# S5 layer and latent attention layer with adaptive modulation and feed-forwards

A Trainium2 kernel in Tile, and a series of changes to it. Each change is traced through the code, then its result is given.

The kernel keeps the activations transposed in `xT` and runs an S5 block with a gated projection, a feed-forward, latent attention and a second feed-forward. The layers' dense projections go through `mm3`, which forms each from three TensorE matmuls on high and low halves, while ScalarE and VectorE split operands, normalise and add residuals. Large operands sit at fixed offsets of a shared arena through `at`, and weights pass through the rings `raw`, `wh` and `wl`. Side work such as the adaptive-modulation products of `ada_jobs` is traced between matmuls by a modelled clock (`tick`, `later`, `spread_out`). The order in which accesses are traced decides which data each read sees, and the framework derives the waits from it.

## The inputs

The reference program's inputs, by name, type and shape:

~~~text
x: float32 [1, 512, 1024]
c: float32 [1, 1024]
positions: int32 [1, 512]
ada_w: float32 [2, 1024, 6144]
ada_b: float32 [2, 6144]
norm1_g: float32 [2, 1024]
norm2_g: float32 [2, 1024]
ffn_w_gate: float32 [2, 1024, 2816]
ffn_w_up: float32 [2, 1024, 2816]
ffn_w_down: float32 [2, 2816, 1024]
s5_lam_re: float32 [1, 64, 64]
s5_lam_im: float32 [1, 64, 64]
s5_log_dt: float32 [1, 64]
s5_b_re: float32 [1, 64, 64, 16]
s5_b_im: float32 [1, 64, 64, 16]
s5_c_re: float32 [1, 64, 16, 64]
s5_c_im: float32 [1, 64, 16, 64]
s5_d: float32 [1, 1024]
s5_w_glu: float32 [1, 1024, 1024]
s5_b_glu: float32 [1, 1024]
kv_ada_w: float32 [1024, 2048]
kv_ada_b: float32 [2048]
kv_norm_g: float32 [1024]
w_kv_a: float32 [1024, 288]
kv_a_norm_g: float32 [256]
w_kv_b: float32 [256, 2048]
k_nope_norm_g: float32 [64]
k_rope_norm_g: float32 [32]
mla_w_dq: float32 [1, 1024, 256]
mla_q_norm_g: float32 [1, 256]
mla_w_uq: float32 [1, 256, 1536]
mla_q_nope_norm_g: float32 [1, 64]
mla_q_rope_norm_g: float32 [1, 32]
mla_w_o: float32 [1, 1024, 1024]
~~~

## The kernel

This version passes the check below. Parts that the changes do not touch are left out, as marked.

~~~python
import heapq
import itertools
from contextlib import ExitStack
import numpy as np
import concourse.bass as bass
import concourse.tile as tile
from concourse import mybir
from concourse.masks import make_identity
F32 = mybir.dt.float32
F32R = mybir.dt.float32r
I32 = mybir.dt.int32
AF = mybir.ActivationFunctionType
ALU = mybir.AluOpType
AX = mybir.AxisListType
P = 128
D = 1024
S = 512
F = 2816
KT = D // P
FT = F // P
H = 16
NOPE = 64
ROPE = 32
VD = 64
QK = NOPE + ROPE
EPS = 1e-6
SCALE = float(np.float32(1.0 / np.sqrt(QK)))
MAGIC = 12582912.0
NEG = -1e30
SIN_C = [1.0, -1.66666666e-01, 8.33333188e-03, -1.98409588e-04, 2.75255616e-06, -2.38893151e-08]
COS_C = [1.0, -0.5, 4.16666651e-02, -1.38888676e-03, 2.47998825e-05, -2.71811842e-07]
EXP_C = [1.0, 0.5, 1.66666667e-01, 4.16666667e-02, 8.33333333e-03, 1.38888889e-03, 1.98412698e-04]
ARENA = 128
class Scratch:
    def __init__(self, trunk, kb):
        self.trunk, self.kb, self.tiles = trunk, kb, {}
    def tile(self, shape, dt, tag, name=None):
        if tag not in self.tiles:
            self.tiles[tag] = self.trunk.at(self.kb, shape, dt)
            self.kb += -(-4 * int(np.prod(shape[1:])) // 32) / 32
        return self.tiles[tag]
class Trunk:
    def __init__(self, ctx, tc, io, out, dbg=None):
# ... lines 44 to 51 left out
        self.const = ctx.enter_context(tc.tile_pool(name="const", bufs=1))
        self.ring = ctx.enter_context(tc.tile_pool(name="ring", bufs=3))
        self.tmp = ctx.enter_context(tc.tile_pool(name="tmp", bufs=2))
        self.psum = None
        self.banks(ps=2, pb=2, tb=3, ac=1)
        self.xT = self.const.tile([P, KT, S], F32, tag="xT", name="xT")
        self.ctx = ctx
    def name(self, s):
        self.n += 1
        return f"{s}_{self.n}"
    def banks(self, **split):
        if self.psum:
            self.psum.__exit__(None, None, None)
        self.split_ = split
        self.psum = self.tc.tile_pool(name=self.name("psum"), bufs=1, space=bass.MemoryType.PSUM, reuse_waits="tile")
        self.psum_ = self.psum.__enter__()
    def traced(self):
        return self.nc.cur_bb.bb.instructions[-1]
# ... lines 70 to 76 left out
    def ps(self, tag="ps"):
        return self.psum_.tile([P, 512], F32, tag=tag, name=self.name(tag), bufs=self.split_[tag])
    def at(self, kb, shape, dt=F32):
        key = (kb, tuple(shape), str(dt))
        if key not in self.placed:
            nm = f"a{int(kb)}"
            self.placed[key] = self.nc.alloc_sbuf_tensor_at(self.name(nm), list(shape), dt,
                                                            offset=self.base + int(kb * 1024)).ap()
        return self.placed[key]
    def tiles(self, kb, n, dt=F32R):
        return [self.at(kb + 2 * k, [P, S], dt) for k in range(n)]
    def tick(self, us):
        self.clock += us
        while self.due and self.due[0][0] <= self.clock:
            heapq.heappop(self.due)[2]()
    def later(self, us, fn):
        heapq.heappush(self.due, (self.clock + us, next(self.order), fn))
    def chain(self, steps):
        left = list(steps)
        def go():
            left.pop(0)[1]()
            if left:
                self.later(left[0][0], go)
        self.later(left[0][0], go)
        return left
    def settle(self, left, n=0):
        while len(left) > n:
            self.clock = max(self.clock, self.due[0][0])
            heapq.heappop(self.due)[2]()
    def transpose(self, out, in_, ident):
        self.nc.tensor.transpose(out=out, in_=in_, identity=ident)
        self.tick(0.107)
    def cst(self, shape, dt=F32, name="c"):
        nm = self.name(name)
        return self.const.tile(shape, dt, tag=nm, name=nm)
    def dump(self, key, ap):
        if key in self.dbg:
            self.nc.sync.dma_start(out=self.dbg[key], in_=ap)
    def mul(self, eng, out, a, b):
        return eng.tensor_tensor(out=out, in0=a, in1=b, op=ALU.mult)
    def add(self, eng, out, a, b):
        eng.tensor_tensor(out=out, in0=a, in1=b, op=ALU.add)
    def sub(self, eng, out, a, b):
        eng.tensor_tensor(out=out, in0=a, in1=b, op=ALU.subtract)
    def poly(self, eng, out, x, coefs):
        eng.tensor_scalar(out=out, in0=x, scalar1=coefs[-1], scalar2=None, op0=ALU.mult)
        for c in reversed(coefs[1:-1]):
            eng.scalar_tensor_tensor(out=out, in0=out, scalar=c, in1=x, op0=ALU.add, op1=ALU.mult)
        eng.tensor_scalar(out=out, in0=out, scalar1=coefs[0], scalar2=None, op0=ALU.add)
    def expm1(self, pool, x, n, want_exp=True):
        v = self.nc.vector
        it = iter(range(9))
        t = lambda dt=F32: pool.tile([P, n], dt, tag=f"e{next(it)}", name=self.name("e"))
# ... lines 130 to 143 left out
    def sincos(self, pool, ang, n):
        v = self.nc.vector
        it = iter(range(9))
        t = lambda: pool.tile([P, n], F32, tag=f"sc{next(it)}", name=self.name("t"))
# ... lines 148 to 163 left out
    def rsqrt(self, pool, ss, n, inv_d, tag):
        v = self.nc.vector
        var = pool.tile([P, n], F32, tag=tag + "v", name=self.name("var"))
        sh = pool.tile([P, n], I32, tag=tag + "s", name=self.name("sh"))
        y = pool.tile([P, n], I32, tag=tag + "y", name=self.name("y"))
        t = pool.tile([P, n], F32, tag=tag + "t", name=self.name("t"))
# ... lines 170 to 200 left out
    def vectors(self, pool):
        nc, io = self.nc, self.io
        rows = pool.tile([P, P], F32, tag="rows_a", name="rows_a")
        at = 0
        for key, n in (("norm1_g", 16), ("norm2_g", 16), ("kv_norm_g", 8), ("s5_b_glu", 8), ("kv_a_norm_g", 2), ("mla_q_norm_g", 2)):
            ap = io[key]
            src = ap.rearrange("(r p) -> r p", p=P) if len(ap.shape) == 1 else ap.rearrange("l (r p) -> (l r) p", p=P)
            nc.scalar.dma_start(out=rows[at:at + n], in_=src)
            at += n
        rows_b = pool.tile([P, P], F32, tag="rows_b", name="rows_b")
# ... lines 211 to 222 left out
    def ada_rows(self, jobs, place):
        nc, v = self.nc, self.nc.vector
        tiles, self.put_off = {}, []
        def load(n, k):
            src, col0, _ = jobs[n]
            tiles[n, k] = place(n, k)
            nc.sync.dma_start(out=tiles[n, k], in_=src[k * P:(k + 1) * P, col0:col0 + 1024])
        def pair(n, i):
            if i == 0:
                self.rows_acc = self.ps("ac")
            ks = (2 * i, 2 * i + 1)
            ws = [tiles.pop((n, k)) for k in ks]
            last = None
            for j in (3, 2, 1, 0):
# ... lines 237 to 239 left out
        def close(at):
            row = self.tmp.tile([P, 512], F32, tag="t1", name=self.name("adrow"))
# ... lines 242 to 253 left out
        steps = []
        for n, (_, _, at) in enumerate(jobs):
            steps += [lambda n=n, i=i: pair(n, i) for i in range(4)]
            steps.append(lambda at=at: close(at))
        return load, steps
    def ada_jobs(self, jobs, w, new, ahead=3):
        nc, v = self.nc, self.nc.vector
        loads = [(src[k * P:(k + 1) * P, col0:col0 + n * P], n) for src, col0, at, n in jobs for k in range(KT)]
        tiles, ends = [], []
        def load():
            if loads:
                src, n = loads.pop(0)
                tiles.append(w(n))
                nc.sync.dma_start(out=tiles[-1], in_=src)
        def product(at, n, k):
            x = tiles.pop(0)
            if k == 0:
                self.acc_ = new(n)
            acc = self.acc_
            if k == 0:
                v.tensor_scalar(out=acc, in0=x, scalar1=self.csil[:, 0:1], scalar2=None, op0=ALU.mult)
            else:
                v.scalar_tensor_tensor(out=acc, in0=x, scalar=self.csil[:, k:k + 1], in1=acc, op0=ALU.mult, op1=ALU.add)
            load()
            if k == KT - 1:
                for a in range(0, n, 4):
                    t = self.tmp.tile([P, 16, 32], F32, tag="t1", name=self.name("at"))
                    v.transpose(out=t.rearrange("a b c -> a (b c)"), in_=acc[:, a * P:(a + 4) * P])
                    if not ends:
                        self.part_ = self.const.tile([P, 8, 4], F32, tag="part", name=self.name("part"), bufs=2)
                    o = at + a - (ends[0] if ends else at)
                    v.tensor_reduce(out=self.part_[:, o:o + 4].rearrange("a m b -> a (m b)"), in_=t, axis=AX.X, op=ALU.add)
                    ends.append(at + a)
                if len(ends) == 2:
                    self.later(3.0, flush)
        def flush():
            if not ends:
                return
            lo, n = ends[0], 4 * len(ends)
            ends.clear()
            pt = self.ps("st")[:, 0:n]
            with self.tc.issue_after(self.last_mm):
                for b in range(4):
                    nc.tensor.matmul(pt[32 * b:32 * b + 32], lhsT=self.fold, rhs=self.part_[:, 0:n, b], start=True, stop=True)
            self.add(v, self.mod[:, lo:lo + n], pt, self.adab[:, lo:lo + n])
        for _ in range(ahead):
            yield load
        for _, _, at, n in jobs:
            for k in range(KT):
                yield lambda at=at, n=n, k=k: product(at, n, k)
        yield flush
    def turned(self, x, half, t, u):
        g = self.nc.gpsimd
        both = lambda a: a.unsqueeze(1).to_broadcast([P, 2, 32])
        self.mul(g, t, x, x)
        self.add(g, u, t[:, 0], t[:, 1])
        self.mul(g, u, u, half)
        self.sub(g, u, half, u)
        self.mul(g, t, x, both(u))
        self.add(g, x, x, t)
# ... lines 314 to 325 left out
    def s5(self, ada):
# ... lines 327 to 329 left out
        with ExitStack() as es:
            sp = es.enter_context(tc.tile_pool(name="s5c", bufs=1))
            early = Scratch(self, W0 + 24)
            wait = lambda ins: tc.issue_after(ins.ins)
            t32 = lambda nm: early.tile([P, 32], F32, tag=nm)
            lam = early.tile([96, P], F32, tag="lam", name="lam")
            nc.sync.dma_start(out=lam[0:32].rearrange("a (b n) -> a b n", b=2),
                              in_=io["s5_lam_re"].rearrange("o (b a) n -> a (o b) n", b=2))
            nc.sync.dma_start(out=lam[32:64].rearrange("a (b n) -> a b n", b=2),
                              in_=io["s5_lam_im"].rearrange("o (b a) n -> a (o b) n", b=2))
            ldt = sp.tile([96, 2], F32, tag="ldt", name="ldt")
            nc.sync.dma_start(out=ldt[64:96], in_=io["s5_log_dt"].rearrange("o (b a) -> a (o b)", b=2))
            braw = self.at(U0, [32, 2, 2, 1024])
            nc.sync.dma_start(out=braw[:, 0], in_=io["s5_b_re"].rearrange("o (b a) n p -> a (o b) (n p)", b=2))
            nc.sync.dma_start(out=braw[:, 1], in_=io["s5_b_im"].rearrange("o (b a) n p -> a (o b) (n p)", b=2))
            craw = self.at(V0, [P, 2, 2, 4, 64])
            for i, key in enumerate(("s5_c_re", "s5_c_im")):
                nc.sync.dma_start(out=craw[:, i], in_=io[key].rearrange("o (b t a) p n -> (o a p) b t n", b=2, t=4))
            xj = self.at(X0, [P, 8, 512])
            xv = io["x"].rearrange("o (c j) (h f) -> h (o c) j f", j=8, h=2)
            for h in range(2):
                nc.sync.dma_start(out=xj[h * 64:(h + 1) * 64], in_=xv[h])
            def place(n, k):
                if k % 4 < 3 and (n > 1 or k < 4):
                    return self.ring.tile([P, 1024], F32, tag="raw", name=self.name("adaw"), bufs=3)
                if k % 4 == 3 and (n > 1 or k < 4):
                    return sp.tile([P, 1024], F32, tag="adaw", name=self.name("adaw"))
# ... lines 357 to 374 left out
            lt = early.tile([P, 96], F32, tag="lt", name="lt")
# ... lines 376 to 403 left out
            pw = sp.tile([P, 9, 2, 32], F32, tag="pw", name="pw")
            pw_r, pw_i = pw[:, :, 0], pw[:, :, 1]
            pw_s, pw_d = (sp.tile([P, 9, 32], F32, tag=n, name=n) for n in ("pw_s", "pw_d"))
# ... lines 407 to 424 left out
            pt = lambda n: [early.tile([P, 4, 2, 32], F32, tag=n + i) for i in "12"]
# ... lines 426 to 448 left out
            sel = sp.tile([P, 2, 2], F32, tag="sel", name="sel")
# ... lines 450 to 454 left out
            r8 = sp.tile([P, 32], F32, tag="r8", name="r8")
# ... lines 456 to 458 left out
            rr = [sp.tile([P, 8, 64], F32, tag=f"rr{i}", name=f"rr{i}") for i in range(2)]
# ... lines 460 to 463 left out
            one, far = (sp.tile([P, 9, 2, 32], F32, tag=n, name=n) for n in ("one", "far"))
            early.kb = V0 + 24
            tmp2, gt = [early.tile([P, 2, 32], F32, tag=n) for n in ("g1", "g2")], pt("gt")
            x = one[:, 1]
            a = early.tile([P, 2, 32], F32, tag="cs")
# ... lines 469 to 479 left out
            tn = lambda n: sp.tile([P, 9, 32], F32, tag=n, name=n)
# ... lines 481 to 493 left out
            turns = [[sp.tile([P, 8, 64], F32, tag=t, name=t) for t in ("tc", "ts")],
                     *([self.at(X0 + kb + 2 * i, [P, 8, 64]) for i in range(2)] for kb in (8, 4))]
            def tables(q):
# ... lines 497 to 502 left out
                k1, k2 = (self.tmp.tile([P, 8, 64], F32, tag="t0", name=self.name("k")) for _ in range(2))
# ... lines 504 to 517 left out
            ss = early.tile([P, 8], F32, tag="ss", name="ss")
            for r in range(8):
                junk = self.tmp.tile([P, 512], F32, tag="t1", name=self.name("junk"))
                nc.scalar.activation(out=junk, in_=xj[:, r], func=AF.Square, accum_out=ss[:, r:r + 1])
            pair = early.tile([P, P], F32, tag="pair", name="pair")
# ... lines 523 to 534 left out
            drow = early.tile([8, 4, 2, 16], F32, tag="drow", name="drow")
# ... lines 536 to 539 left out
            eye = early.tile([P, 16], F32, tag="eye", name="eye")
            v.tensor_reduce(out=eye, in_=self.ident.rearrange("k (a p) -> k p a", p=16), axis=AX.X, op=ALU.add)
            dsk = sp.tile([P, 8, 16], F32, tag="dsk", name="dsk")
# ... lines 543 to 545 left out
            dp = es.enter_context(tc.tile_pool(name="s5d", bufs=1, space=bass.MemoryType.DRAM))
            kk = [self.at(X0 + 2 * i, [P, 2, 15, 16]) for i in range(2)]
            tt = [sp.tile([P, 8, 2, 8, 16], F32, tag="tt", name="tt")] + [self.at(W0 + 8 * q, [P, 8, 2, 8, 16]) for q in range(1, 4)]
            def kernels(q):
                k = kk[q % 2]
                if q < 2:
                    nc.scalar.activation(out=k[:, :, 0:7].rearrange("a h w c -> a h (w c)"), func=AF.Copy, scale=0.0,
                                         in_=self.ones[:, 0:112].unsqueeze(1).to_broadcast([P, 2, 112]))
                pk = self.ps()
                for h in range(2):
                    for n, (i, m) in enumerate(((0, 0), (0, 1), (1, 0), (1, 2))):
                        for j in range(4):
                            nc.tensor.matmul(pk[j * 32:j * 32 + 32, h * P:(h + 1) * P], lhsT=bd[:, q, i, h * 4 + j],
                                             rhs=vv[q][:, m, h * 4 + j].rearrange("a r p -> a (r p)"), start=(n == 0), stop=False)
                    nc.tensor.matmul(pk[:, h * P:h * P + 16], lhsT=self.ident, rhs=dsk[:, q * 2 + h], start=False, stop=True)
                nc.scalar.copy(out=k[:, :, 7:15].rearrange("a h r p -> a h (r p)"), in_=pk[:, 0:256].rearrange("a (h x) -> a h x", h=2))
                kd = dp.tile([8, 2, 16, 15, 16], F32, tag=f"kd{q}", name=f"kd{q}")
                nc.sync.dma_start(out=kd.rearrange("(h j) b p w c -> (j b p) h (w c)", h=2), in_=k.rearrange("a h w c -> a h (w c)"))
                for r in range(8):
                    nc.sync.dma_start(out=tt[q][r * 16:(r + 1) * 16].rearrange("p g b i c -> p (g b) (i c)"),
                                      in_=kd[:, :, :, r:r + 8].rearrange("g b p w c -> p (g b) (w c)"))
            spread = tt[0].rearrange("a g b i c -> a (g b i c)")[:, 0:1024].rearrange("a (l r p) -> a l r p", l=8, r=8)
# ... lines 568 to 570 left out
            for q in range(8):
# ... lines 572 to 581 left out
                for i in range(2):
                    pq = self.ps()
                    for j in range(4):
                        done = nc.tensor.transpose(out=pq[:, j * P:(j + 1) * P], in_=k[:, i, j].rearrange("a r p -> a (r p)"),
                                                   identity=self.ident)
                    copied = nc.scalar.copy(out=ww[q // 2][:, i, here].rearrange("a g n -> a (g n)"), in_=pq)
                with wait(done), tc.issue_after(mapped):
                    if q in (0, 2, 3, 4, 5, 6):
                        step()
                with wait(copied):
                    nc.scalar.activation(out=xn[:, :, 7 - q], in_=xj[:, q].rearrange("a (g p) -> a g p", p=16), func=AF.Copy,
                                         scale=rs[:, q:q + 1])
                with wait(done), wait(copied):
                    residual(q // 2, q % 2)
            with wait(turn):
# ... lines 597 to 599 left out
            mc = sp.tile([P, 2, 8], F32, tag="mc", name="mc")
# ... lines 601 to 606 left out
            sgu = sp.tile([P, 2, 32, 2], F32, tag="sgu", name="sgu")
# ... lines 608 to 611 left out
            def inputs(q):
                pu = self.ps("ad" if q % 3 else "ps")
                for j in range(4):
                    nc.tensor.transpose(out=pu[:, j * P:(j + 1) * P], in_=xn[:, q * 4 + j].rearrange("a r p -> a (r p)"),
                                        identity=self.ident)
                us = u[:, q * 4:(q + 1) * 4].rearrange("a g b c -> a (g b) c")
                mv = [sgu[:, i, q * 4:(q + 1) * 4].rearrange("a g b -> a (g b)").unsqueeze(2).to_broadcast([P, 8, 64])
                      for i in range(2)]
                if q in (2, 3, 5, 6, 7):
                    for j in range(8):
                        gb = [sgu[:, i, q * 4 + j // 2, j % 2:j % 2 + 1] for i in range(2)]
                        nc.scalar.activation(out=us[:, j], in_=pu[:, j * 64:(j + 1) * 64], func=AF.Identity, scale=gb[1], bias=gb[0])
                else:
                    self.mul(v, us, pu.rearrange("a (g c) -> a g c", c=64), mv[1])
                    self.add(v, us, us, mv[0])
            self.banks(zz=4, ps=1, ad=2, ac=1)
            sb = [self.at(W0 + 4 * i, [P, 2, 8, 64]) for i in range(2)]
            zs = {}
            def sums(q):
                zs[q] = [self.ps("zz") for _ in range(2)]
                for i in range(2):
                    for j in range(8):
                        for b in range(2):
                            nc.tensor.matmul(zs[q][i][b * 64:(b + 1) * 64, j * 64:(j + 1) * 64], lhsT=ww[q][:, i, j, b * 64:(b + 1) * 64],
                                             rhs=u[:, q * 8 + j, b], start=True, stop=True)
                nc.scalar.copy(out=rr[q % 2][:, :, 1:64], in_=r8[:, q * 8:q * 8 + 8].unsqueeze(2).to_broadcast([P, 8, 63]))
            def turned(q, back):
                z_r, z_i = (t.rearrange("a (g c) -> a g c", c=64) for t in zs[q])
                tc_, ts_ = turns[q % 3]
                m = [self.tmp.tile([P, 8, 64], F32, tag="t1", name=self.name("m")) for _ in range(2)]
                self.mul(v, m[0], z_i, ts_)
                self.mul(v, m[1], z_r, ts_)
                self.mul(v, z_r, z_r, tc_)
                self.mul(v, z_i, z_i, tc_)
                if not back:
                    self.add(v, z_r, z_r, m[0])
                    self.sub(v, z_i, z_i, m[1])
                    return
                s = sb[q % 2]
                if q < 2:
                    v.memset(s[:, :, :, 0:1], 0.0)
                was = slice(0, 63)
                self.sub(v, s[:, 0, :, 1:64], z_r[:, :, was], m[0][:, :, was])
                self.s5_last = v.scalar_tensor_tensor(out=s[:, 1, :, 1:64], in0=z_i[:, :, was], scalar=-1.0, in1=m[1][:, :, was],
                                                      op0=ALU.mult, op1=ALU.subtract)
            def scan(q):
                for t in zs[q]:
                    v.tensor_tensor_scan(out=t, data0=rr[q % 2].rearrange("a g c -> a (g c)"), data1=t, initial=0.0,
                                         op0=ALU.mult, op1=ALU.add)
# ... lines 661 to 691 left out
            def behind(fn, q):
                nonlocal turn
                with wait(turn):
                    turn = fn(q)
# ... lines 696 to 700 left out
            pair()
            do(kernels, 0)
            do(inputs, 2)
            do(inputs, 3)
# ... lines 705 to 765 left out
    def wsplit(self, shape, src, dst=None):
        nc = self.nc
        raw = self.ring.tile(shape, F32, tag="raw", name=self.name("raw"), bufs=3)
        wh, wl = dst or [self.wring.tile(shape, F32R, tag=t, name=self.name(t)) for t in ("wh", "wl")]
# ... lines 770 to 774 left out
    def wblock(self, w, k0, nk, m0, mw=P, dst=None):
        return self.wsplit([P, nk, mw], w[k0 * P:(k0 + nk) * P, m0:m0 + mw].rearrange("(k p) m -> p k m", p=P), dst)
    def mm3(self, out, lhs, rhs, start, stop):
        mm = self.nc.tensor.matmul
        mm(out, lhsT=lhs[0], rhs=rhs[0], start=start, stop=False)
        mm(out, lhsT=lhs[0], rhs=rhs[1], start=False, stop=False)
        self.last_mm = mm(out, lhsT=lhs[1], rhs=rhs[0], start=False, stop=stop).ins
        self.tick(3 * max(0.107, rhs[0].shape[-1] * 0.000422))
    def split(self, hi, lo, src):
        self.nc.scalar.copy(out=hi, in_=src)
        self.nc.vector.tensor_tensor(out=lo, in0=src, in1=hi.bitcast(F32), op=ALU.subtract)
    def product(self, out, blocks, act, sl):
        at, n = 0, sum(b[0].shape[1] for b in blocks)
        for wh, wl in blocks:
            for k in range(wh.shape[1]):
                hi, lo = act(at)
                self.mm3(out, (wh[:, k], wl[:, k]), (hi[:, sl], lo[:, sl]), at == 0, at == n - 1)
                at += 1
    HALVES = (slice(0, 256), slice(256, 512))
    ALL = slice(0, 512)
    def square(self, m, sl):
        nc = self.nc
        n = sl.stop - sl.start
        if m == 0:
            if sl.start == 0:
                self.sums = self.tmp.tile([P, S], F32, tag="sums", name=self.name("sums"), bufs=1)
            nc.scalar.activation(out=self.sums[:, sl], in_=self.xT[:, m, sl], func=AF.Square)
            return
        sq = self.tmp.tile([P, n], F32, tag="t1", name=self.name("sq"))
        nc.scalar.activation(out=sq, in_=self.xT[:, m, sl], func=AF.Square)
        self.add(nc.vector, self.sums[:, sl], self.sums[:, sl], sq)
    def norm(self, sl, parts):
# ... lines 807 to 810 left out
        def rms():
# ... lines 812 to 817 left out
            st["diag"] = self.tmp.tile([P, n, P], F32, tag="diag", name=self.name("diag"), bufs=1)
            for t in range(n):
                nc.vector.tensor_scalar(out=st["diag"][:, t], in0=self.ident, scalar1=r[:, t:t + 1], scalar2=None, op0=ALU.mult)
        def spread():
            st["rb"] = st["ps"][:, 0:w]
            nc.tensor.matmul(st["rb"], lhsT=self.ones, rhs=st["diag"].rearrange("a t p -> a (t p)"), start=True, stop=True)
        return self.chain([(1.7, rms), (3.1, spread)] + [(0.3 if i == 0 else 0.68, lambda f=f: f(st["rb"])) for i, f in enumerate(parts)])
    def gain(self, g, scale):
        t = self.cst([P, 8], name="sg")
        self.nc.vector.scalar_tensor_tensor(out=t, in0=scale, scalar=1.0, in1=g, op0=ALU.add, op1=ALU.mult)
        return t
    def modulate(self, sg, shift, hi, lo, sl):
        nc, v = self.nc, self.nc.vector
        def part(k, rb):
            t = self.tmp.tile([P, sl.stop - sl.start], F32, tag="t0", name=self.name("xs"))
            v.scalar_tensor_tensor(out=t, in0=self.xT[:, k, sl], scalar=sg[:, k:k + 1], in1=rb, op0=ALU.mult, op1=ALU.mult)
            nc.scalar.activation(out=hi[k][:, sl], in_=t, func=AF.Identity, bias=shift[:, k:k + 1])
            self.last_mod = v.scalar_tensor_tensor(out=lo[k][:, sl], in0=t, scalar=shift[:, k:k + 1], in1=hi[k][:, sl].bitcast(F32),
                                                   op0=ALU.add, op1=ALU.subtract).ins
        return [lambda rb, k=k: part(k, rb) for k in range(KT)]
    def residual(self, m, src, gate, sl):
        self.nc.vector.scalar_tensor_tensor(out=self.xT[:, m, sl], in0=src, scalar=gate[:, m:m + 1], in1=self.xT[:, m, sl],
                                            op0=ALU.mult, op1=ALU.add)
    def outputs(self, blocks, act, done, tail, between):
        for m in range(KT - tail):
            pt = self.ps()
            self.product(pt, blocks(m), act, self.ALL)
            done(m, pt, self.ALL)
        last = [(m, self.ps()) for m in range(KT - tail, KT)]
        for h, sl in enumerate(self.HALVES):
            for m, pt in last:
                self.product(pt[:, sl], blocks(m), act, sl)
                done(m, pt[:, sl], sl)
            between(h)
    def spread_out(self, steps, start, every, gate):
        steps = iter(steps)
        def one():
            step = next(steps, None)
            if step:
                with ExitStack() as es:
                    for ins in gate():
                        es.enter_context(self.tc.issue_after(ins))
                    step()
            return step
        def more():
            if one():
                self.later(every, more)
        def rest():
            while one():
                pass
        self.later(start, more)
        return rest
    def glu(self, between):
        nc = self.nc
        hi, lo = self.tiles(0, KT), self.tiles(16, KT)
        order = [0, 4, 1, 5, 2, 6, 3, 7]
        with self.tc.issue_after(self.s5_last.ins):
            for k in order:
                self.split(hi[k], lo[k], self.gel[:, k])
        gate = self.mod[:, 16:24]
        def done(m, pt, sl):
            t = self.tmp.tile([P, sl.stop - sl.start], F32, tag="t0", name=self.name("sg"))
            nc.scalar.activation(out=t, in_=pt, func=AF.Sigmoid, bias=self.bglu[:, m:m + 1])
            nc.vector.tensor_tensor(out=t, in0=t, in1=self.gel[:, m, sl], op=ALU.mult)
            self.residual(m, t, gate, sl)
            self.square(m, sl)
        def blocks(m):
            dst = [self.at(32 + 8 * m + 4 * i, [P, KT, P], F32R) for i in range(2)] if m < 2 else None
            return [self.wblock(self.io["s5_w_glu"][0], 0, KT, m * P, P, dst)]
        self.outputs(blocks, lambda k: (hi[k], lo[k]), done, 6, between)
    PLACES = ((48, 64, 0, 80), (0, 16, 32, 76))
    def ffn_in(self, l):
        o = l * 48
        hi, lo = (self.tiles(kb, KT) for kb in self.PLACES[l][0:2])
        sg = []
        def part(h):
            if not sg:
                sg.append(self.gain(self.n2g[:, l * 8:(l + 1) * 8], self.mod[:, o + 32:o + 40]))
            sl = self.HALVES[h]
            self.norms[h] = self.norm(sl, self.modulate(sg[0], self.mod[:, o + 24:o + 32], hi, lo, sl))
        return part
    def spare(self, l, i):
        return [self.at((32, 104)[l] + 8 * i + 4 * j, [P, KT, P], F32R) for j in range(2)]
    def ffn(self, l, done, between, extra=()):
        nc, io = self.nc, self.io
        hi, lo, ah, al = (self.tiles(kb, n) for kb, n in zip(self.PLACES[l], (KT, KT, FT, FT)))
        act = lambda k: (hi[k], lo[k])
        rest = self.spread_out(extra, 34.0, 1.8, lambda: (self.last_raw, self.last_mod))
        def after(h):
            if h == 0:
                rest()
            between(h)
        first = range(3)
        for ms in [first] + [(m,) for m in range(len(first), FT)]:
            m0 = ms[0]
            bl = [[self.wblock(io[w][l], 0, KT, m * P, P, self.spare(l, i) if m == 2 else None)
                   for i, w in enumerate(("ffn_w_gate", "ffn_w_up"))] for m in ms]
            pp = [[self.ps(), self.ps()] for m in ms]
            for h, sl in enumerate(self.HALVES if m0 == 0 else (self.ALL,)):
                if m0 == 0:
                    self.settle(self.norms[h])
                for i in range(len(ms)):
                    for b, pt in zip(bl[i], pp[i]):
                        self.product(pt[:, sl], [b], act, sl)
            for i, m in enumerate(ms):
                t = self.tmp.tile([P, S], F32, tag="t0", name=self.name("si"))
                nc.scalar.activation(out=t, in_=pp[i][0], func=AF.Silu)
                nc.vector.tensor_tensor(out=t, in0=t, in1=pp[i][1], op=ALU.mult)
                self.split(ah[m], al[m], t)
        blocks = lambda m: [self.wblock(io["ffn_w_down"][l], k0, nk, m * P) for k0, nk in ((0, 8), (8, 8), (16, 6))]
        gate = self.mod[:, l * 48 + 40:l * 48 + 48]
        def fin(m, pt, sl):
            self.residual(m, pt, gate, sl)
            done(m, sl)
        self.outputs(blocks, lambda k: (ah[k], al[k]), fin, 2 if l else 3, after)
    def emit_out(self, m, sl):
        self.later(1.5, lambda: self.emit(m, sl))
    def emit(self, m, sl):
        nc = self.nc
# ... lines 937 to 942 left out
        o = self.tmp.tile([P, w // P, P], F32, tag="t1", name=self.name("o"))
        nc.scalar.copy(out=o.rearrange("a t p -> a (t p)"), in_=pt[:, 0:w])
        nc.sync.dma_start(out=self.out[0, sl, m * P:(m + 1) * P].rearrange("(t p) f -> p t f", p=P), in_=o)
    def rope_tables(self, pool):
        nc, io, v = self.nc, self.io, self.nc.vector
        pi = pool.tile([4, P], I32, tag="pi", name="pi")
        nc.sync.dma_start(out=pi, in_=io["positions"].rearrange("o (t p) -> (o t) p", p=P))
        rows = pool.tile([4, P], F32, tag="rows", name="rows")
        v.tensor_copy(out=rows, in_=pi)
        pt = self.ps("st")
        self.transpose(pt[:, 0:4], rows, self.ident[0:4, 0:4])
        pf = pool.tile([P, 4], F32, tag="pf", name="pf")
        v.tensor_copy(out=pf, in_=pt[:, 0:4])
        inv = (np.float32(1.0) / (np.float32(10000.0) ** (np.arange(0, ROPE, 2, dtype=np.float32) / np.float32(ROPE)))).astype(np.float32)
        it = pool.tile([P, 16], F32, tag="inv", name="inv")
        for j in range(16):
            v.memset(it[:, j:j + 1], float(inv[j]))
        ang = pool.tile([P, 4, 16], F32, tag="rang", name="rang")
# ... lines 961 to 963 left out
    def rope_gains(self, pool, g, cs):
        gb = pool.tile([P, ROPE], F32, tag=self.name("rg"), name=self.name("rg"))
        self.nc.sync.dma_start(out=gb, in_=g.partition_broadcast(P))
        out = []
        for i, j in ((0, 0), (1, 1), (1, 0), (0, 1)):
# ... lines 969 to 972 left out
    def rotate(self, eng, tabs, x, y, nh, ts=slice(0, 4)):
# ... lines 974 to 977 left out
        ro = self.tmp.tile([P, 2, *n[1:]], F32, tag="sums", name=self.name("ro"), bufs=1)
        t1, t2 = ro[:, 0], ro[:, 1]
        for y_, p, q, op in ((y1, a, b, self.sub), (y2, c, e, self.add)):
            self.mul(eng, t1, x1, p)
            self.mul(eng, t2, x2, q)
            op(eng, y_, t1, t2)
    def mla_setup(self):
        nc, io, v = self.nc, self.io, self.nc.vector
        pool = Scratch(self, 120)
# ... lines 987 to 990 left out
        for t, key in ((self.gk, io["k_nope_norm_g"]), (self.gq, io["mla_q_nope_norm_g"][0])):
            v.memset(t, 1.0)
            nc.sync.dma_start(out=t[0:NOPE], in_=key.unsqueeze(1))
        v.tensor_scalar(out=self.gq, in0=self.gq, scalar1=-SCALE, scalar2=None, op0=ALU.mult)
    OT = [(64 + 4 * i, 66 + 4 * i) for i in range(4)] + [(120, 122), (124, 126), (80, 82), (84, 86)]
    def mla_in(self):
        nc, io, v = self.nc, self.io, self.nc.vector
        sm = self.sm = self.ctx.enter_context(self.tc.tile_pool(name="mla_s", bufs=1))
        xh, xl = self.tiles(48, KT), self.tiles(64, KT)
        self.ckvT = [self.at(80 + 4 * i, [P, 2, S], F32R) for i in range(2)]
        self.qaT = [self.at(88 + 4 * i, [P, 2, S], F32R) for i in range(2)]
        raws = (self.at(32, [P, 4, 288]), self.at(37, [P, 4, 256]))
        bias = (self.at(41, [P, 288]), self.at(42.125, [P, 256]))
        self.krope = sm.tile([P, 4, 1, ROPE], F32, tag="krope", name="krope")
        ss = sm.tile([P, 3, 4], F32, tag="ss_l", name="ss_l")
        sgs, ws, r1 = [], {}, {}
        def tile_done(m, sl):
            self.square(m, sl)
            self.split(xh[m][:, sl], xl[m][:, sl], self.xT[:, m, sl])
        def weights(i):
            src, width = ((io["w_kv_a"], 288), (io["mla_w_dq"][0], 256))[i]
            shift = self.mod[:, (96, 48)[i]:]
            acc = self.tmp.tile([P, width], F32, tag="t0", name=self.name("acc"))
            ws[i] = []
            for k0, n, dst in (((0, 3, None), (3, 3, None), (6, 2, None)), ((0, 3, [self.at(kb, [P, 3, 256], F32R) for kb in (44, 124)]),
                                                                            (3, 3, None), (6, 2, None)))[i]:
                raw = self.ring.tile([P, n, width], F32, tag="raw", name=self.name("raw"), bufs=3)
                wh, wl = dst or [self.wring.tile([P, n, width], F32R, tag=t, name=self.name(t)) for t in ("wh", "wl")]
                nc.sync.dma_start(out=raw, in_=src[k0 * P:(k0 + n) * P].rearrange("(k p) m -> p k m", p=P))
                for j in range(n):
                    k = k0 + j
# ... lines 1022 to 1024 left out
                    if k == 0:
                        v.tensor_scalar(out=acc, in0=raw[:, j], scalar1=shift[:, 0:1], scalar2=None, op0=ALU.mult)
                    else:
                        v.scalar_tensor_tensor(out=acc, in0=raw[:, j], scalar=shift[:, k:k + 1], in1=acc, op0=ALU.mult, op1=ALU.add)
                    ws[i].append((wh[:, j], wl[:, j]))
            return acc
        def add_up(i, acc):
            width = acc.shape[1]
            pt = self.ps("st")[:, 0:width]
            nc.tensor.matmul(pt, lhsT=self.ones, rhs=acc, start=True, stop=True)
            nc.scalar.copy(out=bias[i], in_=pt)
        def rms(h):
# ... lines 1037 to 1048 left out
        def normed(i, t, pt):
            raw = raws[i][:, t]
            v.scalar_tensor_tensor(out=raw, in0=pt, scalar=r1[t // 2][:, t % 2:t % 2 + 1], in1=bias[i], op0=ALU.mult, op1=ALU.add)
            junk = self.tmp.tile([P, 288], F32, tag="t1", name=self.name("junk"))
# ... lines 1053 to 1055 left out
        def turn(i, h):
# ... lines 1057 to 1061 left out
            for f in range(2):
                hi = dst[0][:, f, h * 256:(h + 1) * 256]
                src = pt[:, f * 256:(f + 1) * 256]
                nc.scalar.activation(out=hi, in_=src, func=AF.Copy, scale=g[:, f:f + 1])
                v.scalar_tensor_tensor(out=dst[1][:, f, h * 256:(h + 1) * 256], in0=src, scalar=g[:, f:f + 1], in1=hi.bitcast(F32),
                                       op0=ALU.mult, op1=ALU.subtract)
        def half(h):
            if not h:
                sgs.extend((self.gain(self.kvg, self.mod[:, 104:112]), self.gain(self.n1g[:, 8:16], self.mod[:, 56:64])))
                self.later(1.7, lambda: rms(0))
            else:
                accs[1] = weights(1)
                accs[0] = weights(0)
        accs = {}
        def latents():
            self.eps = [sm.tile([P, 4], F32, tag=t, name=t) for t in ("eps_k", "eps_q")]
# ... lines 1078 to 1104 left out
    def mla(self, done, between):
# ... lines 1106 to 1113 left out
        def mask(i, *c):
            for j in range(2):
                nc.scalar.activation(out=rows[QK:QK + 4, :, i, 0, :, j], func=AF.Copy, scale=c[j],
                                     in_=self.ident[QK:QK + 4, QK:QK + 4].unsqueeze(1).unsqueeze(3).to_broadcast([4, 4, 4, 64]))
# ... lines 1118 to 1126 left out
        rot = self.tmp.tile([P, 4, 4, ROPE], F32, tag="t0", name=self.name("rot"))
# ... lines 1128 to 1141 left out
        warm = self.sm.tile([P, 4], F32, tag="warm", name="warm")
# ... lines 1143 to 1167 left out
        def fin(m, pt, sl):
            self.residual(m, pt, gate, sl)
            done(m, sl)
        self.banks(ps=6, st=2)
        self.outputs(lambda m: [self.wblock(io["mla_w_o"][0], 0, KT, m * P)], lambda k: (oT[0][k], oT[1][k]), fin, 6, between)
    def fill(self, q, h):
# ... lines 1174 to 1176 left out
        if h == 0:
# ... lines 1178 to 1181 left out
            rot = self.tmp.tile([P, 4, 4, ROPE], F32, tag="t0", name=self.name("rot"))
# ... lines 1183 to 1191 left out
    def project(self, q, kv=None, uq=None):
# ... lines 1193 to 1197 left out
        self.hss = self.sm.tile([P, 3, 4, 4], F32, tag="hss", name=self.name("hss"), bufs=2)
    def after(self, ins):
        return self.tc.issue_after(ins) if ins else ExitStack()
    def project_k(self, q, t, first=None):
# ... lines 1202 to 1207 left out
        behind, sk = first or (None, self.tmp.tile([P, 4, NOPE], F32, tag="t1", name=self.name("sk")))
# ... lines 1209 to 1215 left out
        nc.scalar.activation(out=vh, in_=src, func=AF.Copy, scale=r)
        def rest():
            for i in range(2):
                v.scalar_tensor_tensor(out=vl[:, i], in0=src[:, i], scalar=r, in1=vh[:, i].bitcast(F32), op0=ALU.mult, op1=ALU.subtract)
        return rest if first else rest()
    def project_q(self, q, t):
# ... lines 1222 to 1226 left out
        sq = self.tmp.tile([P, 4, QK], F32, tag="t1", name=self.name("sq"))
# ... lines 1228 to 1231 left out
    def mean(self, var, ss, eps, n):
        self.nc.vector.scalar_tensor_tensor(out=var.rearrange("a (t h) -> a t h", h=4), in0=ss, scalar=1.0 / n,
                                            in1=eps.unsqueeze(2).to_broadcast([P, 4, 4]), op0=ALU.mult, op1=ALU.add)
    def norm_k(self, eng):
        r = self.rsqrt(self.sm, lambda var: self.mean(var, self.hss[:, 0], self.eps[0], NOPE), 16, None, "hk")
        kn = self.ktm.rearrange("a t h c -> a (t h) c")[:, :, 0:NOPE]
        self.normed = self.mul(eng, kn, kn, r.unsqueeze(2).to_broadcast([P, 16, NOPE])).ins
    def rotate_q(self, rot, ts=slice(0, 4)):
        self.rotate(self.nc.gpsimd, self.q_tabs, self.qtm[:, ts, :, NOPE:QK], rot[:, ts], 4, ts)
# ... lines 1241 to 1243 left out
        def var(t):
            for i, n in enumerate((NOPE, ROPE)):
                self.mean(t[:, 16 * i:16 * i + 16], ss[:, 1 + i], self.eps[1], n)
# ... lines 1247 to 1251 left out
    def turn(self, h, i, behind=None):
# ... lines 1253 to 1255 left out
        for t in range(4):
            self.transpose(pt[0:QK, t * P:(t + 1) * P], src[:, t, h], self.ident)
        hi, lo = self.heads[h][i]
        self.last_turn = nc.scalar.activation(out=hi[0:QK], in_=pt[0:QK], func=AF.Copy, scale=g)
        with self.after(behind):
            v.scalar_tensor_tensor(out=lo, in0=pt[0:QK], scalar=g, in1=hi[0:QK].bitcast(F32), op0=ALU.mult, op1=ALU.subtract)
    OFF = (0, 128, 384, 768)
    def scores(self, h, n):
# ... lines 1264 to 1266 left out
        mn, su = (self.sm.tile([P, 4], F32, tag=t, name=self.name(t), bufs=3) for t in ("mn", "su"))
# ... lines 1268 to 1280 left out
    def scale(self, p, su):
        rc = self.sm.tile([P, 4], F32, tag="rc", name=self.name("rc"), bufs=3)
# ... lines 1283 to 1290 left out
    PIECES = ((0,), (1,), (2, 3))
# ... lines 1292 to 1316 left out
    def run(self):
        io, v, g = self.io, self.nc.vector, self.nc.gpsimd
        self.setup()
        a0, a1, kv = io["ada_w"][0], io["ada_w"][1], io["kv_ada_w"]
        first = [(a0, at * P, at) for at in (0, 8, 16, 24, 32)]
        halves = lambda src, col, at, n: [(src, (col + 4 * i) * P, at + 4 * i, 4) for i in range(n)]
        later = halves(a0, 40, 40, 2) + halves(kv, 0, 96, 4) + halves(a1, 0, 48, 10)
        self.s5(first)
        self.banks(ps=6, st=2)
        self.wring = self.ctx.enter_context(self.tc.tile_pool(name="wring", bufs=4, reuse_waits="tile"))
        self.glu(self.ffn_in(0))
        self.dump("x1", self.xT)
        mla_part = []
        tile_done, half = self.mla_in()
        buf, acc = itertools.cycle((124, 126)), itertools.cycle((44, 46))
        jobs = self.ada_jobs(later, lambda n: self.at(next(buf), [P, n * P]), lambda n: self.at(next(acc), [P, n * P]), 2)
        self.ffn(0, tile_done, half, itertools.chain([self.mla_setup], jobs))
        self.dump("x2", self.xT)
        self.mla(self.square, self.ffn_in(1))
        self.dump("x3", self.xT)
        buf, acc = itertools.cycle((120, 122)), itertools.cycle((124, 126))
        jobs = self.ada_jobs(halves(a1, 40, 88, 2), lambda n: self.at(next(buf), [P, n * P]), lambda n: self.at(next(acc), [P, n * P]), 2)
        self.ffn(1, self.emit_out, lambda h: None, jobs)
        self.tick(2.0)
        self.psum.__exit__(None, None, None)
_INS = ["x", "c", "positions", "ada_w", "ada_b", "norm1_g", "norm2_g", "ffn_w_gate", "ffn_w_up", "ffn_w_down",
        "s5_lam_re", "s5_lam_im", "s5_log_dt", "s5_b_re", "s5_b_im", "s5_c_re", "s5_c_im", "s5_d", "s5_w_glu", "s5_b_glu",
        "kv_ada_w", "kv_ada_b", "kv_norm_g", "w_kv_a", "kv_a_norm_g", "w_kv_b", "k_nope_norm_g", "k_rope_norm_g",
        "mla_w_dq", "mla_q_norm_g", "mla_w_uq", "mla_q_nope_norm_g", "mla_q_rope_norm_g", "mla_w_o"]
def kernel(**inputs):
# ... lines 1347 to 1350 left out
    for name in _INS:
        a = np.ascontiguousarray(inputs[name])
        arrays[f"in_{name}"] = a
        io[name] = nc.dram_tensor(f"in_{name}", a.shape, mybir.dt.from_np(a.dtype), kind="ExternalInput").ap()
    out = nc.dram_tensor("out_x", (1, S, D), F32, kind="ExternalOutput").ap()
# ... lines 1356 to 1361 left out
~~~

## The check

Each version is built for the chip and then run in the instruction-level simulator with its race detector on. The run must end, and the outputs must be finite and agree with the reference within bounds. A version can fail by a data race (a PSUM bank conflict among them), a semaphore race, a deadlock, NaN or inf, wrong values, a read of memory that it has not written, or a refusal by the build. The simulator fills memory that was never written with NaN and refuses most reads of bytes that still belong to an earlier tile. Tile gives a tile its slot at its first write; tiles of one tag take their slots in the order in which the code first writes them, while other ready work may be reordered; a deadlock over slots is found when the kernel is built.

## Change 1, to the kernel above

~~~diff
--- before.py
+++ after.py
@@ -264,8 +264,9 @@
             if loads:
                 src, n = loads.pop(0)
                 tiles.append(w(n))
-                nc.sync.dma_start(out=tiles[-1], in_=src)
+                nc.scalar.dma_start(out=tiles[-1], in_=src)
         def product(at, n, k):
+            load()
             x = tiles.pop(0)
             if k == 0:
                 self.acc_ = new(n)
@@ -274,7 +275,6 @@
                 v.tensor_scalar(out=acc, in0=x, scalar1=self.csil[:, 0:1], scalar2=None, op0=ALU.mult)
             else:
                 v.scalar_tensor_tensor(out=acc, in0=x, scalar=self.csil[:, k:k + 1], in1=acc, op0=ALU.mult, op1=ALU.add)
-            load()
             if k == KT - 1:
                 for a in range(0, n, 4):
                     t = self.tmp.tile([P, 16, 32], F32, tag="t1", name=self.name("at"))
@@ -898,11 +898,11 @@
         return part
     def spare(self, l, i):
         return [self.at((32, 104)[l] + 8 * i + 4 * j, [P, KT, P], F32R) for j in range(2)]
-    def ffn(self, l, done, between, extra=()):
+    def ffn(self, l, done, between, extra=(), start=34.0, every=1.8):
         nc, io = self.nc, self.io
         hi, lo, ah, al = (self.tiles(kb, n) for kb, n in zip(self.PLACES[l], (KT, KT, FT, FT)))
         act = lambda k: (hi[k], lo[k])
-        rest = self.spread_out(extra, 34.0, 1.8, lambda: (self.last_raw, self.last_mod))
+        rest = self.spread_out(extra, start, every, lambda: (self.last_raw, self.last_mod))
         def after(h):
             if h == 0:
                 rest()
@@ -1328,14 +1328,14 @@
         self.dump("x1", self.xT)
         mla_part = []
         tile_done, half = self.mla_in()
-        buf, acc = itertools.cycle((124, 126)), itertools.cycle((44, 46))
-        jobs = self.ada_jobs(later, lambda n: self.at(next(buf), [P, n * P]), lambda n: self.at(next(acc), [P, n * P]), 2)
-        self.ffn(0, tile_done, half, itertools.chain([self.mla_setup], jobs))
+        buf = itertools.cycle((124, 126, 46))
+        jobs = self.ada_jobs(later, lambda n: self.at(next(buf), [P, n * P]), lambda n: self.at(44, [P, n * P]), 2)
+        self.ffn(0, tile_done, half, itertools.chain([self.mla_setup], jobs), 34.0, 1.9)
         self.dump("x2", self.xT)
         self.mla(self.square, self.ffn_in(1))
         self.dump("x3", self.xT)
-        buf, acc = itertools.cycle((120, 122)), itertools.cycle((124, 126))
-        jobs = self.ada_jobs(halves(a1, 40, 88, 2), lambda n: self.at(next(buf), [P, n * P]), lambda n: self.at(next(acc), [P, n * P]), 2)
+        buf = itertools.cycle((120, 122, 124))
+        jobs = self.ada_jobs(halves(a1, 40, 88, 2), lambda n: self.at(next(buf), [P, n * P]), lambda n: self.at(126, [P, n * P]), 2)
         self.ffn(1, self.emit_out, lambda h: None, jobs)
         self.tick(2.0)
         self.psum.__exit__(None, None, None)
~~~

The change moves the adaptive-weight loads to the ScalarE queue and the head of `product`, rotates three load buffers beside one fixed accumulator, and makes the step timing a parameter. Two things are to be checked: whether every load in `ada_jobs` lands in a buffer whose previous tile `product` has already read, and whether the accumulator at 44 or 126 is read by `v.transpose` before the next job overwrites it.

`load` puts tile s at entry s mod 3 of `buf`, and two `yield load` steps precede the first product. Product n calls `load()` before `tiles.pop(0)`, so it issues tile n + 2 into the entry of tile n − 1. Product n − 1, traced earlier, has read that tile, so the load waits for that read whichever queue issues it. Three tiles at most share three 2 KiB buffers.

In `ffn(0)` these lie outside `ah` (0 to 44), `hi` (from 48) and `al` (80 to 124); in `ffn(1)` they lie above 120, where `al` ends. `spare(0, 1)` holds weights at 44 to 48, but the first group takes 96 `mm3` of 0.324 µs, 31.1 µs, so its reads are traced before the first step at 34.0.

For the accumulator, n is 4, so at k = 7 one `v.transpose` reads all 512 columns into `t`. `flush` later reads `part_`, not the accumulator. The next write is the `tensor_scalar` of k = 0, a later step, which is ordered behind that read.

Verdict: it passes the check.

Result: the version passed the check.

## Change 2, on top of change 1

~~~diff
--- before.py
+++ after.py
@@ -898,11 +898,11 @@
         return part
     def spare(self, l, i):
         return [self.at((32, 104)[l] + 8 * i + 4 * j, [P, KT, P], F32R) for j in range(2)]
-    def ffn(self, l, done, between, extra=(), start=34.0, every=1.8):
+    def ffn(self, l, done, between, extra=(), start=10.0, every=1.55):
         nc, io = self.nc, self.io
         hi, lo, ah, al = (self.tiles(kb, n) for kb, n in zip(self.PLACES[l], (KT, KT, FT, FT)))
         act = lambda k: (hi[k], lo[k])
-        rest = self.spread_out(extra, start, every, lambda: (self.last_raw, self.last_mod))
+        rest = self.spread_out(extra, start, every, lambda: (self.last_mod,))
         def after(h):
             if h == 0:
                 rest()
@@ -1336,7 +1336,7 @@
         self.dump("x3", self.xT)
         buf = itertools.cycle((120, 122, 124))
         jobs = self.ada_jobs(halves(a1, 40, 88, 2), lambda n: self.at(next(buf), [P, n * P]), lambda n: self.at(126, [P, n * P]), 2)
-        self.ffn(1, self.emit_out, lambda h: None, jobs)
+        self.ffn(1, self.emit_out, lambda h: None, jobs, 34.0, 5.0)
         self.tick(2.0)
         self.psum.__exit__(None, None, None)
 _INS = ["x", "c", "positions", "ada_w", "ada_b", "norm1_g", "norm2_g", "ffn_w_gate", "ffn_w_up", "ffn_w_down",
~~~

The change drops `last_raw` from the gate of the spread steps, alters the defaults of `start` and `every`, and passes 34.0 and 5.0 to the second feed-forward. Two things are to be checked: whether `flush` writes `mod[:, 88:96]` before the first `residual` of `ffn(1)` reads it, and whether the loads in `mla_setup` and `ada_jobs` stay ordered against earlier users of their bytes without that edge.

Both calls of `ffn` pass their timing, so the new defaults bind neither. In `ffn(1)` the two jobs make 2 loads, 16 products and a final `flush`. At 34.0 plus 5.0 per step, each rounded up to the next `tick`, the last product is traced at about 123 µs. `ends` is then `[88, 92]`, and `self.later(3.0, flush)` writes `mod[:, 88:96]` at about 126 µs. The 22 values of `m` take the time of 16 `mm3` of 0.648 µs each, 228 µs, before `outputs` begins. Each `residual` there is traced later and reads the finished gate.

`issue_after` draws a NoSync edge, for instructions on the engine of `ins` only; it places no semaphore wait. Bytes are protected by waits derived from traced accesses, and these do not depend on `last_raw`.

In `ffn(0)` the traced order is also unchanged. It still starts its steps at 34.0, after the 31.1 µs of the first group that reads `spare` at 44 to 48. `mla_setup` still precedes the loads into 124 and 126. `al[20]` and `al[21]`, at 120 to 124, are written much later. Removing an edge adds no cycle.

Verdict: it passes the check.

Result: the version passed the check.

## Change 3, to the kernel above

~~~diff
--- before.py
+++ after.py
@@ -264,8 +264,9 @@
             if loads:
                 src, n = loads.pop(0)
                 tiles.append(w(n))
-                nc.sync.dma_start(out=tiles[-1], in_=src)
+                nc.scalar.dma_start(out=tiles[-1], in_=src)
         def product(at, n, k):
+            load()
             x = tiles.pop(0)
             if k == 0:
                 self.acc_ = new(n)
@@ -274,7 +275,6 @@
                 v.tensor_scalar(out=acc, in0=x, scalar1=self.csil[:, 0:1], scalar2=None, op0=ALU.mult)
             else:
                 v.scalar_tensor_tensor(out=acc, in0=x, scalar=self.csil[:, k:k + 1], in1=acc, op0=ALU.mult, op1=ALU.add)
-            load()
             if k == KT - 1:
                 for a in range(0, n, 4):
                     t = self.tmp.tile([P, 16, 32], F32, tag="t1", name=self.name("at"))
@@ -898,7 +898,7 @@
         return part
     def spare(self, l, i):
         return [self.at((32, 104)[l] + 8 * i + 4 * j, [P, KT, P], F32R) for j in range(2)]
-    def ffn(self, l, done, between, extra=()):
+    def ffn(self, l, done, between, extra=(), start=34.0, every=1.8):
         nc, io = self.nc, self.io
         hi, lo, ah, al = (self.tiles(kb, n) for kb, n in zip(self.PLACES[l], (KT, KT, FT, FT)))
         act = lambda k: (hi[k], lo[k])
~~~

The change issues the `ada_jobs` loads from the ScalarE queue, moves `load()` to the head of `product`, and adds `start` and `every` parameters to `ffn`. Two things are to be checked: whether the loads queued on ScalarE wait for earlier accesses of their destinations, and whether the buffers cycled by `buf` hold every outstanding tile until `product` has read it.

Each load writes a tensor placed by `at`, and its accesses are recorded in traced order. The Trainium skill, in "DMA: Bandwidth & Descriptors", says that DMA engines do not wait on semaphores and that the issuing sequencer waits before dispatch. Moving the issue to ScalarE therefore moves where the wait stands, and the load still follows every access of its bytes traced before it. It does not follow a read traced after it.

`buf` in `run` still cycles through two places, 124 and 126, and `ahead` is 2. The two `yield load` steps put tile 0 at 124 and tile 1 at 126, so both buffers are full and unread when product 0 begins. Its first line, `load()`, puts tile 2 at 124. Only then does `x = tiles.pop(0)` return the tensor at 124, and the `tensor_scalar` reads it behind the second load.

`csil[:, 0:1]` thus multiplies the rows of k = 2. Product 1 likewise reads tile 3 at 126, and each product reads two tiles ahead until `loads` is empty. The buffers 120 and 122 of `ffn(1)` repeat this. The columns of `mod` built from these sums are wrong.

Verdict: it gives wrong values.

Result: the version gave wrong values.

~~~text
output 0 (1, 512, 1024): relative error 1.384e+00 (under 2e-2 is asked for); farthest at (0, 210, 781): 45.07918930053711 for -110.76927185058594
~~~

## Change 4, on top of change 1

~~~diff
--- before.py
+++ after.py
@@ -617,13 +617,15 @@
                 us = u[:, q * 4:(q + 1) * 4].rearrange("a g b c -> a (g b) c")
                 mv = [sgu[:, i, q * 4:(q + 1) * 4].rearrange("a g b -> a (g b)").unsqueeze(2).to_broadcast([P, 8, 64])
                       for i in range(2)]
-                if q in (2, 3, 5, 6, 7):
+                if q > 1:
                     for j in range(8):
                         gb = [sgu[:, i, q * 4 + j // 2, j % 2:j % 2 + 1] for i in range(2)]
                         nc.scalar.activation(out=us[:, j], in_=pu[:, j * 64:(j + 1) * 64], func=AF.Identity, scale=gb[1], bias=gb[0])
                 else:
                     self.mul(v, us, pu.rearrange("a (g c) -> a g c", c=64), mv[1])
                     self.add(v, us, us, mv[0])
+                if q == 1:
+                    kernels(0)
             self.banks(zz=4, ps=1, ad=2, ac=1)
             sb = [self.at(W0 + 4 * i, [P, 2, 8, 64]) for i in range(2)]
             zs = {}
@@ -637,7 +639,7 @@
                 nc.scalar.copy(out=rr[q % 2][:, :, 1:64], in_=r8[:, q * 8:q * 8 + 8].unsqueeze(2).to_broadcast([P, 8, 63]))
             def turned(q, back):
                 z_r, z_i = (t.rearrange("a (g c) -> a g c", c=64) for t in zs[q])
-                tc_, ts_ = turns[q % 3]
+                tc_, ts_ = turns[q % 2]
                 m = [self.tmp.tile([P, 8, 64], F32, tag="t1", name=self.name("m")) for _ in range(2)]
                 self.mul(v, m[0], z_i, ts_)
                 self.mul(v, m[1], z_r, ts_)
~~~

The change evaluates `inputs(4)` on ScalarE, calls `kernels(0)` at the end of `inputs(1)`, and indexes `turns` by `q % 2` in `turned`. Two things are to be checked: whether `turned` reads for each `q` the entry of `turns` that `tables` filled for it, and whether `kernels(0)`, also reached through `do(kernels, 0)`, finds its operands written and `kk[0]`, `kd0` and `tt[0]` free.

`turns` holds three pairs: `tc` and `ts`, the pair from `X0` + 8 and the pair from `X0` + 4. Four values of `q` share them, since `r8[:, q * 8:q * 8 + 8]` cuts a `[P, 32]` tile in four. In the version it starts from, `turned` selects `turns[q % 3]`: entries 0, 1, 2, 0. The diff leaves `tables` alone, so the tables still sit where that rule finds them.

`turns[q % 2]` selects 0, 1, 0, 1. `turned(2, ...)` multiplies `zs[2]` by entry 0, which serves q = 0 and q = 3, and never reads entry 2. `turned(3, ...)` reads entry 1, the tables of q = 1. `scan` applies only the real factors of `rr`, so the rotation along the scan comes from these tables. The states written to `sb` for half of the groups carry other groups' phases: finite, but wrong.

The added `kernels(0)` runs the same body as `do(kernels, 0)`. It writes `kk[0]` (1,920 bytes at `X0`), `kd0` and `tt[0]`, and touches neither `zs` nor `turns`, so it cannot correct those products.

Verdict: it gives wrong values.

Result: the version gave wrong values.

~~~text
output 0 (1, 512, 1024): relative error 2.635e-02 (under 2e-2 is asked for); farthest at (0, 136, 266): -43.152259826660156 for -31.18655776977539
~~~
